# Regrouping of the attention transposes and the last weighting on the tensor engine, with the matching Scalar and Vector steps

A Trainium2 kernel in raw Bass, reviewed for correctness before it was run.

## The reference

~~~python
import jax, jax.numpy as jnp
from jax import lax
import numpy as np
D_MODEL = 1024
BATCH = 1
SEQ = 2048
DEPTH = 1
CHUNK = 64
ROPE_THETA = 10000.0
EPS = 1e-6
NEG_INF = -1e30
ATT_HEAD_DIM = 64
ATT_WIDTH = D_MODEL // 2
ATT_HEADS = ATT_WIDTH // ATT_HEAD_DIM
ATT_KV_HEADS = ATT_HEADS // 4
ATT_GROUP = ATT_HEADS // ATT_KV_HEADS
KV_WIDTH = ATT_KV_HEADS * ATT_HEAD_DIM
WINDOW = 128
WINDOW_CHUNKS = WINDOW // CHUNK
WIN_KEYS = WINDOW_CHUNKS * CHUNK
HGRN_WIDTH = D_MODEL - ATT_WIDTH
HGRN_EXPAND = 128
HGRN_HEADS = HGRN_WIDTH // HGRN_EXPAND
HGRN_HEAD_K = HGRN_EXPAND
HGRN_HEAD_V = HGRN_WIDTH // HGRN_HEADS
D_MIX = ATT_WIDTH + HGRN_WIDTH
_IN_SIZES = (ATT_WIDTH, KV_WIDTH, KV_WIDTH, ATT_WIDTH,
             HGRN_WIDTH, HGRN_WIDTH, HGRN_WIDTH, HGRN_WIDTH)
P_IN = int(sum(_IN_SIZES))
SPLIT_POINTS = tuple(int(v) for v in np.cumsum(_IN_SIZES)[:-1])
kernel_name = "hybrid_swa_sink_hgrn2_block"
def rmsnorm(x, w):
    xf = x.astype(jnp.float32)
    y = xf * lax.rsqrt(jnp.mean(xf * xf, axis=-1, keepdims=True) + EPS) * w.astype(jnp.float32)
    return y.astype(x.dtype)
def rope(x, pos):
    half = x.shape[-1] // 2
    inv = ROPE_THETA ** (-jnp.arange(half, dtype=jnp.float32) / half)
    ang = pos.astype(jnp.float32)[:, None] * inv[None, :]
    cos = jnp.cos(ang)[None, :, None, :]
    sin = jnp.sin(ang)[None, :, None, :]
    xf = x.astype(jnp.float32)
    x1, x2 = xf[..., :half], xf[..., half:]
    out = jnp.concatenate([x1 * cos - x2 * sin, x2 * cos + x1 * sin], axis=-1)
    return out.astype(x.dtype)
def _shift_chunks(t, j, nc):
    if j == 0:
        return t
    pad = ((0, 0), (j, 0)) + ((0, 0),) * (t.ndim - 2)
    return jnp.pad(t, pad)[:, :nc]
def sliding_window_sink_attention(q, k, v, sinks):
    B, S = q.shape[0], q.shape[1]
    nc = S // CHUNK
    qc = q.reshape(B, nc, CHUNK, ATT_KV_HEADS, ATT_GROUP, ATT_HEAD_DIM)
    kc = k.reshape(B, nc, CHUNK, ATT_KV_HEADS, ATT_HEAD_DIM)
    vc = v.reshape(B, nc, CHUNK, ATT_KV_HEADS, ATT_HEAD_DIM)
    order = range(WINDOW_CHUNKS - 1, -1, -1)
    kb = jnp.concatenate([_shift_chunks(kc, j, nc) for j in order], axis=2)
    vb = jnp.concatenate([_shift_chunks(vc, j, nc) for j in order], axis=2)
    src_chunk = (jnp.arange(nc)[:, None] - (WINDOW_CHUNKS - 1)
                 + jnp.arange(WIN_KEYS)[None, :] // CHUNK)
    valid = src_chunk >= 0
    scale = ATT_HEAD_DIM ** -0.5
    s = jnp.einsum('bclhgd,bcmhd->bchglm', qc, kb).astype(jnp.float32) * scale
    s = jnp.where(valid[None, :, None, None, None, :], s, NEG_INF)
    sink = sinks.astype(jnp.float32).reshape(1, 1, ATT_KV_HEADS, ATT_GROUP, 1, 1)
    sink = jnp.broadcast_to(sink, s.shape[:-1] + (1,))
    p = jax.nn.softmax(jnp.concatenate([s, sink], axis=-1), axis=-1)[..., :-1]
    o = jnp.einsum('bchglm,bcmhd->bclhgd', p.astype(v.dtype), vb)
    return o.reshape(B, S, ATT_WIDTH)
def hgrn2_chunkwise(q, f_logit, i, lb):
    B, S = q.shape[0], q.shape[1]
    nc = S // CHUNK
    f32 = jnp.float32
    f = lb[None, None] + (1.0 - lb[None, None]) * jax.nn.sigmoid(f_logit.astype(f32))
    log_f = jnp.log(f)
    kk = 1.0 - f
    qf = q.astype(f32).reshape(B, nc, CHUNK, HGRN_HEADS, HGRN_HEAD_K)
    kf = kk.reshape(B, nc, CHUNK, HGRN_HEADS, HGRN_HEAD_K)
    vf = i.astype(f32).reshape(B, nc, CHUNK, HGRN_HEADS, HGRN_HEAD_V)
    G = jnp.cumsum(log_f.reshape(B, nc, CHUNK, HGRN_HEADS, HGRN_HEAD_K), axis=2)
    q_dec = qf * jnp.exp(G)
    k_dec = kf * jnp.exp(-G)
    causal = jnp.tril(jnp.ones((CHUNK, CHUNK), dtype=bool))
    A = jnp.einsum('bclhk,bcmhk->bchlm', q_dec, k_dec)
    A = jnp.where(causal[None, None, None], A, 0.0)
    o_intra = jnp.einsum('bchlm,bcmhv->bclhv', A, vf)
    G_last = G[:, :, -1]
    k_to_end = kf * jnp.exp(G_last[:, :, None] - G)
    U = jnp.einsum('bclhk,bclhv->bchkv', k_to_end, vf)
    decay = jnp.exp(G_last)
    def step(state, inp):
        d, u = inp
        return d[..., None] * state + u, state
    S0 = jnp.zeros((B, HGRN_HEADS, HGRN_HEAD_K, HGRN_HEAD_V), f32)
    _, S_prev = lax.scan(step, S0, (jnp.moveaxis(decay, 1, 0), jnp.moveaxis(U, 1, 0)))
    S_prev = jnp.moveaxis(S_prev, 0, 1)
    o_inter = jnp.einsum('bclhk,bchkv->bclhv', q_dec, S_prev)
    o = (o_intra + o_inter).reshape(B, S, HGRN_HEADS, HGRN_HEAD_V)
    return o.astype(q.dtype)
def setup_inputs(seed: int = 0) -> dict:
    key = jax.random.key(seed)
    ks = jax.random.split(key, 8)
    x = jax.random.normal(ks[0], (BATCH, SEQ, D_MODEL), jnp.float32)
    w_norm_pre = 1.0 + 0.01 * jax.random.normal(ks[1], (DEPTH, D_MODEL), jnp.float32)
    w_in = jax.random.normal(ks[2], (DEPTH, D_MODEL, P_IN), jnp.float32) * D_MODEL ** -0.5
    attn_sinks = 0.5 * jax.random.normal(ks[3], (DEPTH, ATT_HEADS), jnp.float32)
    hgrn_lb = 0.1 * jax.random.normal(ks[4], (DEPTH + 1, HGRN_WIDTH), jnp.float32)
    hgrn_norm = 1.0 + 0.01 * jax.random.normal(ks[5], (DEPTH, HGRN_HEAD_V), jnp.float32)
    w_out = jax.random.normal(ks[6], (DEPTH, D_MIX, D_MODEL), jnp.float32) * D_MIX ** -0.5
    w_norm_post = 1.0 + 0.01 * jax.random.normal(ks[7], (DEPTH, D_MODEL), jnp.float32)
    return {"x": x, "w_norm_pre": w_norm_pre, "w_in": w_in, "attn_sinks": attn_sinks,
            "hgrn_lb": hgrn_lb, "hgrn_norm": hgrn_norm, "w_out": w_out,
            "w_norm_post": w_norm_post}
def reference(x, w_norm_pre, w_in, attn_sinks, hgrn_lb, hgrn_norm, w_out, w_norm_post):
    B, S = x.shape[0], x.shape[1]
    pos = jnp.arange(S, dtype=jnp.int32)
    lb_all = jnp.cumsum(jax.nn.softmax(hgrn_lb.astype(jnp.float32), axis=0), axis=0)
    for l in range(DEPTH):
        h = rmsnorm(x, w_norm_pre[l])
        proj = h @ w_in[l]
        q_a, k_a, v_a, z_a, q_r, f_r, i_r, z_r = jnp.split(proj, SPLIT_POINTS, axis=-1)
        q_a = rope(q_a.reshape(B, S, ATT_HEADS, ATT_HEAD_DIM), pos)
        k_a = rope(k_a.reshape(B, S, ATT_KV_HEADS, ATT_HEAD_DIM), pos)
        v_a = v_a.reshape(B, S, ATT_KV_HEADS, ATT_HEAD_DIM)
        o_a = sliding_window_sink_attention(q_a, k_a, v_a, attn_sinks[l]) * jax.nn.silu(z_a)
        lb = lb_all[l].reshape(HGRN_HEADS, HGRN_HEAD_K)
        o_r = hgrn2_chunkwise(q_r.reshape(B, S, HGRN_HEADS, HGRN_HEAD_K),
                              f_r.reshape(B, S, HGRN_HEADS, HGRN_HEAD_K),
                              i_r.reshape(B, S, HGRN_HEADS, HGRN_HEAD_V), lb)
        o_r = rmsnorm(o_r, hgrn_norm[l]).reshape(B, S, HGRN_WIDTH) * jax.nn.silu(z_r)
        y = jnp.concatenate([o_a, o_r], axis=-1) @ w_out[l]
        x = x + rmsnorm(y, w_norm_post[l])
    return x
_drawn_inputs = setup_inputs
def setup_inputs(seed=0):
    import zlib
    import numpy as np
    out = dict(_drawn_inputs(seed))
    spreads = {}
    factors = {'w_norm_pre': 3.397, 'attn_sinks': 64.0, 'hgrn_norm': 37.797, 'w_norm_post': 46.243}
    for name, (base, spread) in spreads.items():
        noise = np.random.default_rng([zlib.crc32(name.encode()), seed]).standard_normal(out[name].shape)
        drawn = base * np.exp(spread * noise) if base else spread * noise
        out[name] = __import__('jax').numpy.asarray(drawn.astype(out[name].dtype))
    for name, factor in factors.items():
        out[name] = (out[name] * factor).astype(out[name].dtype)
    return out
~~~

## The kernel before

This version passed the check below.

Parts that the change does not touch are left out, as marked.

~~~python
import math
from contextlib import ExitStack
import numpy as np
import concourse.bass as bass
from concourse import mybir
FP32 = mybir.dt.float32
FP32R = mybir.dt.float32r
INT32 = mybir.dt.int32
ALU = mybir.AluOpType
ACT = mybir.ActivationFunctionType
AX = mybir.AxisListType
P = 128
SEQ, D_MODEL = 2048, 1024
N = 512
TILES = SEQ // N
KT = D_MODEL // P
CHUNK = 64
CHUNKS = N // CHUNK
PAIRS = N // P
HEADS = 4
QT = 4
EPS = 1e-6
NEG_INF = -1e30
SCALE = 0.125
ROPE_THETA = 10000.0
K_TILE, V_TILE = 0, 1
Q0, Z0 = 2, 2 + QT
H0 = Z0 + QT
OUT0 = H0 + 4 * HEADS
WT = OUT0 + KT
ROPE_TILES = [K_TILE] + [Q0 + j for j in range(QT)]
RAW_SLOTS = 4
SPLIT_SLOT = [s for r in (4, 4, 4, 4, 4, 4, 4, 3, 3) for s in range(r)]
SPLIT_SLOT = SPLIT_SLOT * (TILES - 1) + [w % 4 for w in range(WT)]
assert len(SPLIT_SLOT) == TILES * WT and OUT0 == 26
SCORES0 = Z0 + 2
PAIR0 = H0 + 3
XSQ = [s for s in range(PAIR0 + 3, OUT0) if (s - 1 - H0) % 4 != 0][:KT]
MIXA = {SCORES0 + CHUNKS + 4: (0, 1), SCORES0 + CHUNKS + 5: (2, 3)}
H_PARTS = {OUT0 + 1: (0, 1, 2), OUT0 + 2: (3, 4, 5), OUT0 + 3: (6, 7)}
XSUM = 2
V_TURN = 4
LAST = [(b, k) for ks in (range(KT - 2), range(KT - 2, KT)) for b in (0, 1) for k in ks] + [(b, k) for b in (2, 3) for k in range(KT)]
def forget(h):
    return H0 + 4 * h
def query(h):
    return H0 + 4 * h + 1
def value(h):
    return H0 + 4 * h + 2
def gate(h):
    return H0 + 4 * h + 3
def out_step(h):
    return gate(h) + (4 if h < HEADS - 1 else 2)
def before(i):
    return next((j for j in range(i - 1, -1, -1) if SPLIT_SLOT[j] == SPLIT_SLOT[i]), None)
def split_at(s):
    return [w for w in (s + 2, s + 3) if w - s == (2 if w % WT in (0, 1, 2, 31, 32, 33) else 3)]
def splits(t, s):
    return [t * WT + w for w in split_at(s) if 2 < t * WT + w < FRESH]
LATE = 6
FRESH = WT + LATE
DVE_LOW = range(3, FRESH)
FIRST_SPLIT = 2
ENTRY = [(w, k - lag, part) for first, last in ((0, 4), (4, 6), (6, 8)) for w in (K_TILE, V_TILE)
         for k in range(first, last + 1) for lag, part in ((0, 0), (1, 1), (1, 2)) if first <= k - lag < last]
Y_POOL = (0, 2)
FILL = {1: 1, 2: 2}
class Count:
    def __init__(self, sem, per_tile):
        self.sem, self.per_tile = sem, per_tile
    def start(self, engine):
        engine.sem_inc(self.sem, self.per_tile)
    def after(self, tile, i):
        assert -self.per_tile <= i < self.per_tile
        return tile * self.per_tile + (self.per_tile + i + 1)
def hybrid_block(nc, x, x_rows, weights, cos, sin, vectors, w_post, squares, out, kept):
    ctx = ExitStack()
    with ctx:
        def sb(name, shape, dt=FP32):
            return ctx.enter_context(nc.sbuf_tensor(name, [P] + shape, dt))
        def sem(name):
            return ctx.enter_context(nc.semaphore(name))
        x_in = sb("x_in", [KT, N])
        h_hi, h_lo = sb("h_hi", [KT, N], FP32R), sb("h_lo", [KT, N], FP32R)
        mix_hi, mix_lo = sb("mix_hi", [KT, N], FP32R), sb("mix_lo", [KT, N], FP32R)
        w_raw = sb("w_raw", [RAW_SLOTS, KT, P])
        w_hi, w_lo = (sb(n, [max(SPLIT_SLOT) + 1, KT, P], FP32R) for n in ("w_hi", "w_lo"))
        q_gate = sb("q_gate", [2 * QT, N])
        queries = q_gate[:, 0:QT, :].rearrange("p q n -> p (q n)").rearrange(
            "p (h c j n) -> p h c j n", h=2, c=CHUNKS, j=2)
        k_t = sb("k_t", [2, PAIRS + 1, CHUNK])
        k_slots = k_t[:, :, :, :].rearrange("p s i n -> p (s i) n")
        v_t = sb("v_t", [N])
        cos_t, sin_t = sb("cos_t", [N]), sb("sin_t", [N])
        f_a, f_b, f_c, f_d = (sb(f"f_{c}", [N]) for c in "abcd")
        g_a, g_b = sb("g_a", [N]), sb("g_b", [N])
        q_even, k_mid = sb("q_even", [N]), sb("k_mid", [N])
        q_mid = (q_even, v_t)
        v_r, z_r, h_mix = sb("v_r", [N]), sb("z_r", [N]), sb("h_mix", [N])
        probs = sb("probs", [8, P])
        probs_t = sb("probs_t", [8, P])
        v_win = sb("v_win", [CHUNKS, P])
        kv_tok = sb("kv_tok", [2, N])
        a_t = sb("a_t", [N])
        carry = sb("carry", [HEADS, P])
        read_state = sb("read_state", [PAIRS, P])
        x_sq, x_acc, x_scale = sb("x_sq", [N]), sb("x_acc", [N]), sb("x_scale", [N])
        reset = sb("reset", [N])
        ones_r = sb("ones_r", [P], FP32R)
        ones = ones_r[:, :].bitcast(FP32)
        sq_in = sb("sq_in", [2, P])
        ident = sq_in[:, 0, :]
        causal = sq_in[:, 1, :].bitcast(INT32)
        w_post_t = sb("w_post_t", [2, N])
        vec = sb("vec", [KT + 1 + 2 * HEADS + 8])
        w_pre, w_head = vec[:, 0:KT], vec[:, KT:KT + 1]
# ... lines 117 to 132 left out
        bank = [ctx.enter_context(nc.psum_tensor(f"bank{i}", [P, N], FP32)) for i in range(4)]
        head_b = bank[3]
        score_b, turn_b = (ctx.enter_context(nc.psum_tensor(n, [P, 2, N], FP32)) for n in ("score_b", "turn_b"))
# ... lines 136 to 305 left out
        def _(pe):
# ... lines 307 to 329 left out
            def scores(t, q):
# ... lines 331 to 335 left out
                for h in range(HEADS):
                    if gate(h) + 1 == SCORES0 + 2 * q:
                        pe.wait_ge(kv_ready.sem, kv_ready.after(t, h))
                for odd in range(2):
                    for hp in range(2):
                        for g in range(2):
                            half = slice(64 * g, 64 * g + 64)
                            mm = pe.matmul(score_b[:, g, pair(2 * odd + hp)],
                                           queries[half, hp, 2 * q + odd, :, :].rearrange("p j n -> p (j n)"),
                                           k_slots[half, q:q + PAIRS + odd + 1:PAIRS + odd, :], start=True, stop=True)
                mm.then_inc(scored.sem, 1)
            def turn(t, q):
                pe.wait_ge(gated.sem, gated.after(t, q - 1))
                pe.wait_ge(p_normed.sem, p_normed.after(t, q))
                for b in range(8):
                    for j in range(2):
                        half = slice(64 * j, 64 * j + 64)
                        mm = pe.transpose(turn_b[:, j, chunk(b)], probs[half, b, :], ident[half, half])
                mm.then_inc(turned.sem, 1)
            def weigh(t, q):
                pe.wait_ge(p_turned.sem, p_turned.after(t, q))
                if q == 0:
                    pe.wait_ge(v_win_ready.sem, v_win_ready.after(t, 0))
                for odd in range(2):
                    for g in range(2):
                        i = 4 * g + 2 * odd
                        mm = pe.matmul(att_o[64 * g:64 * g + 64, 2 * P * odd:2 * P * (odd + 1)], v_win[:, 2 * q + odd, 64 * g:64 * g + 64],
                                       probs_t[:, i:i + 2, :].rearrange("p h n -> p (h n)"), start=True, stop=True)
                mm.then_inc(weighed.sem, 1)
            def turn_values(t):
                pe.wait_ge(tile_read.sem, tile_read.after(t, V_TILE))
                pe.wait_ge(y_read.sem, y_read.after(t, -2))
                for p in range(PAIRS):
                    mm = pe.transpose(value_b[:, pair(p)], v_t[:, pair(p)], ident)
                mm.then_inc(values_turned.sem, 1)
            def head_scores(t, h):
                pe.wait_ge(k_mid_done.sem, k_mid_done.after(t, h))
                pe.wait_ge(tile_read.sem, tile_read.after(t, value(h)))
                pe.wait_ge(m_sub.sem, m_sub.after(t, PAIRS - 1 if gate(h) >= SCORES0 + CHUNKS else (gate(h) - SCORES0) // 2))
                pe.wait_ge(o_rstd.sem, o_rstd.after(t, h - 2))
                for a, src in enumerate((k_mid, v_r)):
                    for p in range(PAIRS):
                        for j in range(2):
                            half = slice(64 * j, 64 * j + 64)
                            mm = pe.transpose(score_b[:, j, chunk(PAIRS * a + p)], src[half, pair(p)], ident[half, half])
                mm.then_inc(kv_turned.sem, 1)
                if t + 1 < TILES or h == 0:
                    pe.wait_ge(carried.sem, carried.after(t, h - 1))
                else:
                    pe.wait_ge(state_done.sem, state_done.after(t, h - 1))
                for p in range(PAIRS):
                    mm = pe.matmul(head_b[:, pair(p)], k_mid[:, pair(p)], q_mid[h % 2][:, pair(p)], start=True, stop=True)
                mm.then_inc(a_done.sem, 1)
            def head_states(t, h):
                pe.wait_ge(kv_ready.sem, kv_ready.after(t, h))
                pe.wait_ge(a_masked.sem, a_masked.after(t, h))
                for p in range(state_pairs(t)):
                    mm = pe.matmul(head_b[:, pair(p)], kv_tok[:, 0, pair(p)], kv_tok[:, 1, pair(p)], start=True, stop=True)
                mm.then_inc(u_done.sem, 1)
            def head_out(t, h):
                pe.wait_ge(state_done.sem, state_done.after(t, h))
                pe.wait_ge(o_gated.sem, o_gated.after(t, h - 1))
                for p in range(PAIRS):
                    empty = t == 0 and p == 0
                    mm = pe.matmul(out_b[:, pair(p)], kv_tok[:, 1, pair(p)], a_t[:, pair(p)],
                                   start=True, stop=empty, skip_group_check=True)
                    if not empty:
                        mm = pe.matmul(out_b[:, pair(p)], read_state[:, p, :], q_mid[h % 2][:, pair(p)],
                                       start=False, stop=True, skip_group_check=True)
                mm.then_inc(o_done.sem, 1)
            def head_sum(t, h):
                pe.wait_ge(o_low.sem, o_low.after(t, h))
                pe.matmul(score_b[:, 1, :], ones_r[:, :], o_sq_hi, start=True, stop=False, skip_group_check=True)
                pe.matmul(score_b[:, 1, :], ones_r[:, :], o_sq_lo, start=False, stop=True,
                          skip_group_check=True).then_inc(o_summed.sem, 1)
            def between(t, w, m):
                q, odd = divmod(w - SCORES0, 2)
                if w == XSUM and m == (0 if t else 16):
                    pe.wait_ge(stored[1], 32)
                    sum_x(t)
                if w == V_TURN and m == 12:
                    turn_values(t)
                if m == 4 and not odd:
                    if 0 <= q < PAIRS:
                        scores(t, q)
                    if 1 <= q <= PAIRS:
                        turn(t, q - 1)
                for h in range(HEADS):
                    if w == out_step(h) and m == (12 if h < HEADS - 1 else 16):
                        head_out(t, h)
                    if w == gate(h) and m == 12:
                        head_scores(t, h)
                    if h and w == gate(h) + 1 and m == 16:
                        head_states(t, h)
                    if w == out_step(h) + 1 and m == (16 if h < HEADS - 1 else 18):
                        head_sum(t, h)
                if m == 20 and not odd and 1 <= q <= PAIRS:
                    weigh(t, q - 1)
                if w == gate(0) + 1 and m == 20:
                    head_states(t, 0)
            pe.wait_ge(dve_setup, 1)
            for i in range(6):
                pe.matmul(head_b[:, 0:P], ones, ones, start=True, stop=True)
            for t in range(TILES):
                if t == 0:
                    for w, k, part in ENTRY:
                        if k == 0 and part == 0:
                            pe.wait_ge(y_read.sem, y_read.after(0, (2, 3)[w] - 8))
                            pe.wait_ge(hi_half[w], 1)
                        if k == 0 and part == 1:
                            pe.wait_ge(lo_half[w], 1)
                        if k == KT // 2 and part == 0:
                            pe.wait_ge(hi_split.sem, hi_split.after(0, w))
                        if k == KT // 2 and part == 1:
                            wait_split(pe, 0, w)
                        if w == K_TILE and part == 0:
                            for i in range(FILL.get(k, 0)):
                                pe.matmul(head_b[:, 0:P], ones, ones, start=True, stop=True)
                        if part == 0:
                            pe.wait_ge(h_hi_done.sem, h_hi_done.after(0, k))
                        if part == 2:
                            pe.wait_ge(h_lo_done.sem, h_lo_done.after(0, k))
                        products(t, w, 3 * k + part, 3 * k + part == 3 * KT - 1)
                for w in range(0 if t else V_TILE + 1, OUT0):
                    wait_split(pe, t, w)
                    if w < 4:
                        pe.wait_ge(y_read.sem, y_read.after(t, (2, 3, 1, 7)[w] - 8))
                    else:
                        pe.wait_ge(tile_read.sem, tile_read.after(t, w - (4 if w <= query(0) + 3 else 3)))
                    for m in range(3 * KT):
                        if w == 0 and m % 3 == 0:
                            pe.wait_ge(h_lo_done.sem, h_lo_done.after(t, m // 3))
                        between(t, w, m)
                        products(t, w, m, m == 3 * KT - 1)
                pe.wait_ge(mixa_lo.sem, mixa_lo.after(t, QT - 1))
                pe.wait_ge(kv_ready.sem, kv_ready.after(t, HEADS - 1))
                order = [(2 * w + i, b) for w in range(3) for b in range(4) for i in range(2)] + [(KT - 2, b) for b in range(4)]
                step = 3 * (KT - 1)
                for i, (k, b) in enumerate(order):
                    for part in range(3):
                        between(t, OUT0 + (3 * i + part) // step, (3 * i + part) % step)
                        if part == 0 and i % 8 == 0:
                            wait_split(pe, t, OUT0 + i // 8)
                        if part == 0 and k == 0 and b:
                            pe.wait_ge(tile_read.sem, tile_read.after(t, OUT0 - 4 + b))
                        if part == 0 and i % 8 == 0 and k == KT - 2:
                            pe.wait_ge(mixh_lo.sem, mixh_lo.after(t, HEADS - 2))
                        mm = out_product(t, 0, k, b, part)
                    if i % 8 == 7:
                        mm.then_inc(tile_done.sem, 1)
                pe.wait_ge(mixh_lo.sem, mixh_lo.after(t, HEADS - 1))
                for b in range(4):
                    for part in range(3):
                        mm = out_product(t, 0, KT - 1, b, part)
                if t + 1 < TILES:
                    for w in range(4):
                        wait_split(pe, t, OUT0 + 4 + w)
                        for b in range(4):
                            for k in (2 * w, 2 * w + 1):
                                for part in range(3):
                                    mm = out_product(t, 1, k, b, part)
                        if w < 3:
                            mm.then_inc(tile_done.sem, 1)
                else:
                    for b, k in LAST:
                        if b == 0 and k % 2 == 0:
                            wait_split(pe, t, OUT0 + 4 + k // 2)
                        for part in range(3):
                            out_product(t, 1, k, b, part)
        @block.scalar
        def _(act):
# ... lines 507 to 576 left out
            for t in range(TILES):
                links[0] = 0
                for s in range(WT):
                    q, odd = divmod(s - SCORES0, 2)
                    h, kind = divmod(s - 1 - H0, 4) if H0 < s <= OUT0 else (0, None)
                    z = s - 1 - Z0 if 0 <= s - 1 - Z0 < QT else None
# ... lines 583 to 590 left out
                    if s - 1 in ROPE_TILES:
# ... lines 592 to 598 left out
                        copy.then_inc(swapped.sem, 1)
                    if z is not None:
                        gate_first(t, z)
                    if kind == 0:
                        act.wait_ge(tile_read.sem, tile_read.after(t, forget(h)))
                        log1p_exp(t, f_b[:, :], f_a[:, :]).then_inc(f_ln.sem, 1)
                    if not odd and 1 <= q <= PAIRS:
                        act.wait_ge(turned.sem, turned.after(t, q - 1))
                        act.activation(probs_t[:, :, :].rearrange("p b (j n) -> p j b n", j=2),
# ... lines 608 to 616 left out
                    for head in range(HEADS):
                        if s == gate(head):
                            act.wait_ge(kv_turned.sem, kv_turned.after(t, head))
                            act.activation(kv_tok[:, :, :].rearrange("p a (b j n) -> p j (a b) n", j=2, n=CHUNK),
                                           score_b[:, :, :].rearrange("p j (b n) -> p j b n", n=CHUNK), ACT.Copy).then_inc(kv_ready.sem, 1)
                    if z is not None:
                        gate_second(t, z)
                    if kind == 0:
# ... lines 625 to 628 left out
                    for head in range(HEADS):
                        if s == out_step(head) + 2:
                            act.wait_ge(head_mixed.sem, head_mixed.after(t, head))
                            act.activation(mix_hi[:, QT + head, :], h_mix[:, :], ACT.Copy).then_inc(mixh_hi.sem, 1)
                    for i in splits(t, s) if s > K_TILE + 1 or s + t == 0 else ():
                        split_hi(i)
                    if not odd and 0 <= q < PAIRS:
                        exp_scores(t, q)
                    if kind == 0:
                        act.wait_ge(f_gate.sem, f_gate.after(t, h))
                        act.activation(f_b[:, :], f_b[:, :], ACT.Ln).then_inc(f_log.sem, 1)
                    for head in range(HEADS):
                        if s == out_step(head):
                            act.wait_ge(o_done.sem, o_done.after(t, head))
                            act.activation(o_sq_hi, out_b, ACT.Square)
                            act.activation(o_sq[:, :], out_b, ACT.Square).then_inc(o_squared.sem, 1)
                        if s == out_step(head) + 1:
                            act.wait_ge(o_summed.sem, o_summed.after(t, head))
                            rstd(t, score_b[:, 1, :], o_scale[:, :], P).then_inc(o_rstd.sem, 1)
                    if s == V_TURN + 1:
                        turned_v = by_pair(value_b)
                        act.wait_ge(values_turned.sem, values_turned.after(t, 0))
# ... lines 651 to 679 left out
        def _(dve):
# ... lines 681 to 814 left out
                        last = dve.reduce_max(top[:, :].rearrange("p (g c h) -> p g c h", g=2, c=2)[:, :, c, :],
                                              by_chunk(src)[:, :, c, :, keys], axis=AX.X)
                    then(t, last)
                else:
                    then(t, dve.reduce_max(top[:, :], src, axis=AX.X))
                then(t, dve.tensor_tensor(s_max[:, :], top[:, :], sink8[:, :], ALU.max))
                dve.tensor_tensor(sink_d[:, :], sink8[:, :], s_max[:, :], ALU.subtract)
                dve.wait_ge(turned.sem, turned.after(t, q - 1))
                if t == 0 and q == 0:
                    for c, keys in ((0, slice(0, CHUNK)), (1, slice(0, P))):
                        last = dve.tensor_tensor(by_chunk(probs[:, :, :])[:, :, c, :, keys], by_chunk(src)[:, :, c, :, keys],
                                                 by_chunk(wide(s_max[:, :]))[:, :, c, :, keys], ALU.subtract)
                else:
                    last = dve.tensor_tensor(probs[:, :, :], src, wide(s_max[:, :]), ALU.subtract)
                last.then_inc(m_sub.sem, 1)
            def softmax_sums(t, q):
                dve.wait_ge(p_exp.sem, p_exp.after(t, q))
                then(t, dve.reduce_sum(s_sum[:, :], probs[:, :, :], axis=AX.X))
                then(t, dve.tensor_tensor(s_sum[:, :], s_sum[:, :], sink_d[:, :], ALU.add))
                then(t, dve.reciprocal(s_inv[:, :], s_sum[:, :]))
                dve.tensor_tensor(probs[:, :, :], probs[:, :, :], s_inv[:, :].unsqueeze(2).broadcast_to([P, 8, P]),
                                  ALU.mult).then_inc(p_normed.sem, 1)
            def copy_y(t, half, b):
                dve.wait_ge(y_squared.sem, y_squared.after(t, 4 * half + b))
                dve.tensor_tensor(q_gate[:, 2 * b + half, :], y_bank[half][b][:, :], w_post_t[:, half, :], ALU.mult).then_inc(y_read.sem, 1)
            for t in range(TILES):
                links[0] = 0
                for s in range(WT):
                    q, odd = divmod(s - SCORES0, 2)
                    h_of, kind = divmod(s - 1 - H0, 4) if H0 < s <= OUT0 else (0, None)
                    if kind == 3:
                        mask_head(t, h_of)
                    if s - 2 in ROPE_TILES:
                        rope_turn(t, ROPE_TILES.index(s - 2))
                    if 0 <= s - 1 - Z0 < QT:
                        gate_scale(t, s - 1, s - 1 - Z0)
                    if kind == 3:
                        gate_scale(t, gate(h_of), QT + h_of)
                    if kind == 0:
                        dve.wait_ge(tile_done.sem, tile_done.after(t, forget(h_of)))
                        dve.wait_ge(k_mid_done.sem, k_mid_done.after(t, h_of - 1))
                        dve.wait_ge(roped.sem, roped.after(t, QT))
                        dve.tensor_tensor(f_b[:, :], acc(forget(h_of))[:, :], x_scale[:, :], ALU.mult).then_inc(tile_read.sem, 1)
                    if s - 1 == V_TILE:
                        dve.wait_ge(tile_done.sem, tile_done.after(t, V_TILE))
                        dve.tensor_tensor(v_t[:, :], acc(V_TILE)[:, :], x_scale[:, :], ALU.mult).then_inc(tile_read.sem, 1)
                    for h in range(HEADS):
                        if s == out_step(h) + 1:
                            gate_head(t, h)
                        if s == out_step(h) + 2:
                            mix_head(t, h)
                            if h == HEADS - 1:
                                dve.wait_ge(mixh_hi.sem, mixh_hi.after(t, h))
                                dve.tensor_tensor(mix_lo[:, KT - 1, :], h_mix[:, :], mix_hi[:, KT - 1, :], ALU.subtract).then_inc(mixh_lo.sem, 1)
                    if kind == 2:
                        dve.wait_ge(tile_done.sem, tile_done.after(t, query(h_of)))
                        dve.wait_ge(o_done.sem, o_done.after(t, h_of - 2))
                        dve.wait_ge(f_d_scaled.sem, f_d_scaled.after(t, h_of))
                        dve.tensor_tensor(q_mid[h_of % 2][:, :], acc(query(h_of))[:, :], f_d[:, :], ALU.mult).then_inc(tile_read.sem, 1)
                        dve.wait_ge(head_mixed.sem, head_mixed.after(t, h_of - 2))
                        dve.wait_ge(tile_done.sem, tile_done.after(t, value(h_of)))
                        dve.tensor_tensor(v_r[:, :], acc(value(h_of))[:, :], x_scale[:, :], ALU.mult).then_inc(tile_read.sem, 1)
                        then(t, dve.tensor_tensor(to_next[:, :], to_end[:, h_of % 2, 0:PAIRS - 1], to_mid[:, h_of % 2, 1:], ALU.mult))
                    for k in H_PARTS.get(s, ()) if t + 1 < TILES else ():
                        low_h(t + 1, k)
                    if not odd and 0 <= q < PAIRS:
                        softmax_first(t, q)
                    if odd and 0 <= q < PAIRS:
                        softmax_sums(t, q)
                    if 0 <= s - 1 - Z0 < QT:
                        gate_first(t, s - 1 - Z0)
                    if kind == 0:
                        dve.wait_ge(f_ln.sem, f_ln.after(t, h_of))
                        dve.scalar_tensor_tensor(f_a[:, :], f_b[:, :], 0.0, f_a[:, :], ALU.min, ALU.subtract).then_inc(f_arg.sem, 1)
                    if odd and 1 <= q <= PAIRS:
                        gates = q_gate[:, QT:, pair(q - 1)].rearrange("p j (c n) -> p j c n", c=2)
                        dve.wait_ge(weighed.sem, weighed.after(t, q - 1))
                        if q == 1:
                            dve.wait_ge(gate_done.sem, gate_done.after(t, QT - 1))
                        dve.tensor_tensor(gates, att_o.rearrange("p (c j n) -> p j c n", c=2, j=QT), gates,
                                          ALU.mult).then_inc(gated.sem, 1)
                    for h in range(HEADS):
                        if s == out_step(h) - 1 and h < HEADS - 1:
                            carry_head(t, h)
                    if kind == 1:
                        dve.wait_ge(f_exp.sem, f_exp.after(t, h_of))
                        dve.wait_ge(a_done.sem, a_done.after(t, h_of - 1))
                        dve.tensor_tensor(k_mid[:, :], f_a[:, :], f_b[:, :], ALU.mult).then_inc(k_mid_done.sem, 1)
                        dve.tensor_tensor(f_d[:, :], f_d[:, :], x_scale[:, :], ALU.mult).then_inc(f_d_scaled.sem, 1)
                    if kind == 3:
                        gate_first(t, QT + h_of)
                    if 0 <= s - 1 - Z0 < QT:
                        dve.wait_ge(stored[1], t * 48 + 32)
                        gate_second(t, s - 1 - Z0, q_gate[:, s - 1 - Z0 + QT, :])
                    if kind == 0:
                        dve.wait_ge(f_sig.sem, f_sig.after(t, h_of))
                        then(t, dve.tensor_scalar(f_b[:, :], f_a[:, :], lb_rest[:, h_of:h_of + 1], lb[:, h_of:h_of + 1],
                                                  ALU.mult, ALU.add))
                        dve.tensor_scalar(f_a[:, :], f_b[:, :], -1.0, 1.0, ALU.mult, ALU.add).then_inc(f_gate.sem, 1)
                    if kind == 3:
                        gate_second(t, QT + h_of, z_r[:, :])
                        if h_of == HEADS - 1:
                            carry_head(t, h_of)
                    if odd and q == PAIRS:
                        dve.tensor_copy(k_t[:, 0, PAIRS, :], k_t[:, 1, PAIRS - 1, :])
                        dve.tensor_copy(v_win[64:128, 0, :], v_win[64:128, CHUNKS - 1, :])
                    if kind == 0:
                        dve.wait_ge(f_log.sem, f_log.after(t, h_of))
                        then(t, dve.tensor_tensor_scan(f_c[:, :], reset[:, :], f_b[:, :], 0.0, ALU.mult, ALU.add))
                        then(t, dve.tensor_copy(g_mid[:, :], by_pair(f_c[:, :])[:, :, CHUNK - 1]))
                        dve.tensor_tensor(by_pair(f_c[:, :]), by_pair(f_c[:, :]), g_mid[:, :].unsqueeze(2).broadcast_to([P, PAIRS, P]),
                                          ALU.subtract).then_inc(f_scan.sem, 1)
                    for i in splits(t, s):
                        if i in DVE_LOW:
                            split_lo(i)
                    if s == OUT0 + 4:
                        for b in range(4):
                            copy_y(t, 0, b)
                        dve.tensor_scalar(y_bias[:, :], y_sq[:, 0:4], 1.0 / D_MODEL, EPS, ALU.mult, ALU.add).then_inc(y_biased.sem, 1)
                for b in range(4):
                    copy_y(t, 1, b)
                    if b == 0:
                        dve.wait_ge(res_loaded, t * 32 + 32)
                    dve.wait_ge(y_rstd.sem, y_rstd.after(t, b))
                    dve.wait_ge(y_read.sem, y_read.after(t, 4 + b))
                    for half in range(b in Y_POOL, 2):
                        y = q_gate[:, 2 * b + half, :]
                        dve.scalar_tensor_tensor(y, y, y_scale[:, b:b + 1], x_in[:, 2 * b + half, :], ALU.mult, ALU.add).then_inc(finished.sem, 1)
            assert links[0] == dve_step.per_tile - HEADS, links[0]
        @block.gpsimd
        def _(pool):
            for c in (lo_split, o_low, mixa_lo, mixh_lo, x_added,
                      y_scaled, finished_pool):
                c.start(pool)
            def split_lo(i):
                pool.wait_ge(hi_split.sem, hi_split.after(0, 0) + i)
                if i in (DVE_LOW.start, DVE_LOW.stop):
                    pool.wait_ge(lo_split.sem, lo_split.after(0, 0) + i - 1)
                s = SPLIT_SLOT[i]
                pool.tensor_tensor(w_lo[:, s, :, :], w_raw[:, i % RAW_SLOTS, :, :], w_hi[:, s, :, :], ALU.subtract).then_inc(lo_split.sem, 1)
            def add_x(tile, k):
                pool.wait_ge(x_squared.sem, x_squared.after(tile, k))
                pool.wait_ge(x_added.sem, x_added.after(tile, k - 2))
                pool.tensor_tensor(x_acc[:, :], x_acc[:, :], x_sq[:, :], ALU.add).then_inc(x_added.sem, 1)
            pool.memset(carry[:, :, :], 0.0)
            pool.memset(k_t[:, 0, PAIRS, :], 0.0)
            pool.memset(v_win[:, 0, :], 0.0)
            pool.memset(a_t[:, :], 0.0)
            pool.memset(probs[:, :, :].rearrange("p (g c h) m -> p g c h m", g=2, c=2)[:, :, 0, :, CHUNK:], NEG_INF).then_inc(pool_setup, 1)
            pool.wait_ge(lo_split.sem, lo_split.after(0, 2))
            for t in range(TILES):
                for s in range(WT):
                    q, odd = divmod(s - SCORES0, 2)
                    h_of, kind = divmod(s - 1 - H0, 4) if H0 < s <= OUT0 else (0, None)
                    for h in range(HEADS):
                        if s == out_step(h) + 1:
                            pool.wait_ge(o_squared.sem, o_squared.after(t, h))
                            pool.tensor_tensor(o_sq_lo, o_sq[:, :], o_sq_hi, ALU.subtract).then_inc(o_low.sem, 1)
                    if s - 1 in XSQ[1:] and t + 1 < TILES:
                        add_x(t + 1, XSQ.index(s - 1))
                    for j in MIXA.get(s - 1, ()):
                        pool.wait_ge(mixa_hi.sem, mixa_hi.after(t, j))
                        pool.tensor_tensor(mix_lo[:, j, :], q_gate[:, QT + j, :], mix_hi[:, j, :], ALU.subtract).then_inc(mixa_lo.sem, 1)
                    for h in range(HEADS):
                        if s == out_step(h) + 3 and h < HEADS - 1:
                            pool.wait_ge(mixh_hi.sem, mixh_hi.after(t, h))
                            pool.tensor_tensor(mix_lo[:, QT + h, :], h_mix[:, :], mix_hi[:, QT + h, :],
                                               ALU.subtract).then_inc(mixh_lo.sem, 1)
                    for i in splits(t, s):
                        if i not in DVE_LOW:
                            split_lo(i)
                pool.wait_ge(y_read.sem, y_read.after(t, 3))
                pool.wait_ge(res_loaded, t * 32 + 32)
                for b in Y_POOL:
                    y = q_gate[:, 2 * b, :]
                    pool.wait_ge(y_rstd.sem, y_rstd.after(t, b))
                    pool.tensor_tensor(y, y, y_scale[:, b:b + 1].broadcast_to([P, N]), ALU.mult).then_inc(y_scaled.sem, 1)
                    pool.wait_ge(y_scaled.sem, y_scaled.after(t, b // 2))
# ... lines 993 to 1014 left out
def kernel(x, w_norm_pre, w_in, attn_sinks, hgrn_lb, hgrn_norm, w_out, w_norm_post):
# ... lines 1016 to 1034 left out
    aps = [nc.dram_tensor(name, a.shape, FP32, kind="ExternalInput").ap() for name, a in arrays.items()]
    out = nc.dram_tensor("out", (SEQ, D_MODEL), FP32, kind="ExternalOutput").ap()
    kept = [nc.dram_tensor(f"kept_{part}", (WT * P, KT * P), FP32, kind="Internal").ap() for part in ("hi", "lo")]
# ... lines 1038 to 1041 left out
~~~

## The change

The change gathers the small attention matmuls into fewer breaks in the projection stream. The value transposes move from the middle of step 4 to the break that already holds `scores(t, 0)`. The last pair's `weigh` moves from step 16 to the break at step 17 that holds `head_out(t, 0)` and `head_scores(t, 1)`. The Vector engine's last gating and the carry-over copies of keys and values move one step later to follow it.

~~~diff
--- before.py
+++ after.py
@@ -38,9 +38,9 @@
 XSQ = [s for s in range(PAIR0 + 3, OUT0) if (s - 1 - H0) % 4 != 0][:KT]
 MIXA = {SCORES0 + CHUNKS + 4: (0, 1), SCORES0 + CHUNKS + 5: (2, 3)}
 H_PARTS = {OUT0 + 1: (0, 1, 2), OUT0 + 2: (3, 4, 5), OUT0 + 3: (6, 7)}
 XSUM = 2
-V_TURN = 4
+V_TURN = SCORES0
 LAST = [(b, k) for ks in (range(KT - 2), range(KT - 2, KT)) for b in (0, 1) for k in ks] + [(b, k) for b in (2, 3) for k in range(KT)]
 def forget(h):
     return H0 + 4 * h
 def query(h):
@@ -412,15 +412,17 @@
                 q, odd = divmod(w - SCORES0, 2)
                 if w == XSUM and m == (0 if t else 16):
                     pe.wait_ge(stored[1], 32)
                     sum_x(t)
-                if w == V_TURN and m == 12:
+                if w == V_TURN and m == 4:
                     turn_values(t)
                 if m == 4 and not odd:
                     if 0 <= q < PAIRS:
                         scores(t, q)
                     if 1 <= q <= PAIRS:
                         turn(t, q - 1)
+                if w == out_step(0) and m == 12:
+                    weigh(t, PAIRS - 1)
                 for h in range(HEADS):
                     if w == out_step(h) and m == (12 if h < HEADS - 1 else 16):
                         head_out(t, h)
                     if w == gate(h) and m == 12:
@@ -428,9 +430,9 @@
                     if h and w == gate(h) + 1 and m == 16:
                         head_states(t, h)
                     if w == out_step(h) + 1 and m == (16 if h < HEADS - 1 else 18):
                         head_sum(t, h)
-                if m == 20 and not odd and 1 <= q <= PAIRS:
+                if m == 20 and not odd and 1 <= q < PAIRS:
                     weigh(t, q - 1)
                 if w == gate(0) + 1 and m == 20:
                     head_states(t, 0)
             pe.wait_ge(dve_setup, 1)
@@ -885,9 +887,11 @@
                         gate_first(t, s - 1 - Z0)
                     if kind == 0:
                         dve.wait_ge(f_ln.sem, f_ln.after(t, h_of))
                         dve.scalar_tensor_tensor(f_a[:, :], f_b[:, :], 0.0, f_a[:, :], ALU.min, ALU.subtract).then_inc(f_arg.sem, 1)
-                    if odd and 1 <= q <= PAIRS:
+                    if s == SCORES0 + 2 * PAIRS + 2:
+                        q = PAIRS
+                    if odd and 1 <= q < PAIRS or s == SCORES0 + 2 * PAIRS + 2:
                         gates = q_gate[:, QT:, pair(q - 1)].rearrange("p j (c n) -> p j c n", c=2)
                         dve.wait_ge(weighed.sem, weighed.after(t, q - 1))
                         if q == 1:
                             dve.wait_ge(gate_done.sem, gate_done.after(t, QT - 1))
@@ -914,9 +918,9 @@
                     if kind == 3:
                         gate_second(t, QT + h_of, z_r[:, :])
                         if h_of == HEADS - 1:
                             carry_head(t, h_of)
-                    if odd and q == PAIRS:
+                    if s == SCORES0 + 2 * PAIRS + 2:
                         dve.tensor_copy(k_t[:, 0, PAIRS, :], k_t[:, 1, PAIRS - 1, :])
                         dve.tensor_copy(v_win[64:128, 0, :], v_win[64:128, CHUNKS - 1, :])
                     if kind == 0:
                         dve.wait_ge(f_log.sem, f_log.after(t, h_of))
~~~

## The check

The check is the build for the chip, then a run in the instruction-level simulator with its race detector on. The run must end, and the outputs must be finite and agree with the reference within bounds. The ways it can end:

A. it passes
B. a data race: two accesses to the same memory (SBUF, PSUM or DRAM) that nothing orders, a PSUM bank conflict among them
C. a semaphore race: a wait that different increments can meet, or an increment or clear that is not ordered with a wait and can change what the wait sees
D. deadlock or hang: instructions wait on each other for ever, whether the build finds the cycle, the simulator stops, or the run times out
E. NaN or inf turns up in an output or on the way
F. wrong values: finite, but they differ from the reference by more than the check allows
G. a read of memory that was never written or still holds another tile's data, or an access out of bounds
H. the build refuses the kernel: no space, an operand or instruction that the hardware rules do not allow, or a check of the builder such as low-precision accumulation
I. the chip stops the program with an error

## The review, before the run

Numbers used: `Z0`=6, `SCORES0`=8, `H0`=10, `OUT0`=26, `out_step(0)`=`gate(1)`=17, `PAIRS`=4.

**Counts.**
- `weigh` runs for q=0,1,2 at w=10,12,14, m=20, and for q=3 at w=17, m=12. That is four `weighed` increments per tile, in the old order.
- `gated` increments at s=11,13,15,18, still four. At s=18 `divmod(10, 2)` gives (5, 0), and `q = PAIRS` corrects it. Nothing later in that trip uses q wrongly.
- `values_turned` still increments once per tile, and the ACT copy moves with `V_TURN + 1` to s=9.

**Late weigh.** `weigh(t, 3)` waits for `p_turned(3)` (ACT s=16) and stands before `head_out(t, 0)` in the same `between` call. The turn bank that `out_b` appears to reuse is therefore still evacuated first. `probs_t` is next rewritten only after a later `turned`, which follows this weigh on PE. Safe.

**Late gating.** At DVE s=18, `gate_head(t, 0)` comes before the gating and depends on PE w=17, m=12. PE waits for `gated(3)` only in the next tile's `turn`. The Pool side of `MIXA` is at s=21 and 22, so a cycle is unlikely, although the ACT side is not shown.

**Carry copies.** Both copies follow the wait on `weighed(3)`, so the reads of `k_t` and `v_win` are finished. The next tile's ACT write of `v_win` is behind `values_turned`. That is behind `tile_read(V_TILE)` on DVE, which comes after the copies. Safe.

**v_t.** It doubles as `q_mid[1]`, rewritten at s=17 after `tile_done(query(1))`. PE is then past w=8. Safe.

**value_b (least trust).** Its definition is not shown. PSUM has eight banks, as the Trainium skill's PSUM page states. `bank` takes four, `score_b` two and `turn_b` two, so `value_b` must alias one of these.
- The accumulator banks are excluded. In the old code step 5 reused the V tile's bank after only `tile_read(1)`, and the other three were in use.
- The wait `y_read.after(t, -2)` points to `y_bank[1][2]`, most plausibly half of `turn_b`.

If it lies in `score_b`, `scores(t, 0)` overwrites it directly after `turn_values`, before ACT has copied it.

If it lies in `turn_b`, `turn(t, 0)` at w=10, m=4 overwrites both halves. Its visible waits are `gated.after(t, -1)`, which is the previous tile, and `p_normed.after(t, 0)`. The chain behind `p_normed(0)` is DVE `softmax_sums` at s=9, then `p_exp(0)`, then ACT `exp_scores(t, 0)` at s=8.

Formerly the ACT copy at s=5 preceded that exp in program order, so `p_normed(0)` covered it. Now the copy is at s=9, after the exp, and is not covered.

The copy also follows ACT's `gate_second(t, 2)`, which by its pairing needs DVE's `gate_first(t, 2)`. DVE issues that after `softmax_sums(t, 0)`. The copy then comes after `p_normed(0)`, not before it.

Other PE waits before the overwrite do not close the gap:
- `tile_read` 5 and 6 come from earlier steps.
- The split for w=10 is made at s=7, or is loaded in later tiles.
- The score bank reuse in `scores(t, 1)` needs only `m_sub(0)`.
- `v_win_ready` is awaited in `weigh(t, 0)` at m=20, which is after the turn at m=4.

Only about one projection step of PE work separates the ACT read from the PE write, and no semaphore does. A happens-before detector should report it. The hidden lines of `scores` could hold a saving wait, but the explicit `v_win_ready` wait in `weigh` suggests they do not.

**Numerics, shapes, space.** Operands and layouts are unchanged. No new allocation or uninitialised read appears.

Chances: A 0.18, B 0.72, C 0.01, D 0.03, E 0.01, F 0.03, G 0.01, H 0.005, I 0.005.

Forecast: B

## The result

The version failed with a data race.

~~~text
PsumBankConflict: PSUM bank conflict (core 0): Activation READ(turn_b) and the earlier PE WRITE(turn_b) both use PSUM bank 7, partitions 0-31, and nothing orders them: the earlier instruction is PE instruction #276 and engine Activation is only synchronized with PE instructions through #238. Two engines may not access one 2048-byte PSUM bank within the same 32-partition quadrant at the same time, reads included and whether or not their bytes overlap (here partitions 0-127 on PE and 0-63 on Activation): the bank is one single-ported RAM per partition and the hardware does not arbitrate. On trn2 the NEFF runs to completion and NRT reports TRAINIUM_NC_ERROR_TYPE_PSUM_COLLISION (NRT_EXEC_COMPLETED_WITH_ERR, code 1004), a colliding read can return corrupted data and a colliding Activation or DVE write is mostly dropped; measured for every pairing of a PE write, an Activation read or write and a DVE read or write in one block, clean across quadrants and across banks. Order the two with a semaphore wait, or put them on different banks. (neuron-cc's scheduler fences such pairs, in a pass concourse does not run; Tile serializes the accesses to each PSUM bank.)
Prior Instruction I-1054 :  PE Matmult out=[dt.float32@turn_b_set+512:[[1024, 128], [1, 64]]] in=[dt.float32@sq_in_set+16448:[[256, 64], [1, 64]], dt.float32@probs_set+65536:[[1024, 64], [1, 128]]] start_tensor_calc=True stop_tensor_calc=True is_transpose=True tile_size=(64, 128) tile_position=(64, 0) 
Current Instruction I-5748 : ACT Activation wait:S[values_turned]>=2 out=[dt.float32@v_win_set:[[1024, 64], [256, 4], [1, 128]]] in=[dt.float32@turn_b_set+512:[[1024, 64], [1, 512]], 0, 1, 0] func=ActivationFunctionType.Copy 
~~~

## The repair

A later version passed the same check. Against the failing version:

~~~diff
--- before.py
+++ after.py
@@ -341,27 +341,27 @@
                         for g in range(2):
                             half = slice(64 * g, 64 * g + 64)
                             mm = pe.matmul(score_b[:, g, pair(2 * odd + hp)],
                                            queries[half, hp, 2 * q + odd, :, :].rearrange("p j n -> p (j n)"),
                                            k_slots[half, q:q + PAIRS + odd + 1:PAIRS + odd, :], start=True, stop=True)
                 mm.then_inc(scored.sem, 1)
             def turn(t, q):
                 pe.wait_ge(gated.sem, gated.after(t, q - 1))
                 pe.wait_ge(p_normed.sem, p_normed.after(t, q))
+                if q == 0:
+                    pe.wait_ge(v_win_ready.sem, v_win_ready.after(t, 0))
                 for b in range(8):
                     for j in range(2):
                         half = slice(64 * j, 64 * j + 64)
                         mm = pe.transpose(turn_b[:, j, chunk(b)], probs[half, b, :], ident[half, half])
                 mm.then_inc(turned.sem, 1)
             def weigh(t, q):
                 pe.wait_ge(p_turned.sem, p_turned.after(t, q))
-                if q == 0:
-                    pe.wait_ge(v_win_ready.sem, v_win_ready.after(t, 0))
                 for odd in range(2):
                     for g in range(2):
                         i = 4 * g + 2 * odd
                         mm = pe.matmul(att_o[64 * g:64 * g + 64, 2 * P * odd:2 * P * (odd + 1)], v_win[:, 2 * q + odd, 64 * g:64 * g + 64],
                                        probs_t[:, i:i + 2, :].rearrange("p h n -> p (h n)"), start=True, stop=True)
                 mm.then_inc(weighed.sem, 1)
             def turn_values(t):
                 pe.wait_ge(tile_read.sem, tile_read.after(t, V_TILE))
                 pe.wait_ge(y_read.sem, y_read.after(t, -2))
~~~

## Which parts matter

Each of these was run through the same check:

- only the part of the repair at lines 350 to 350 (from `for b in range(8):`) of the failing version: passed the check
- only the part of the repair at lines 357 to 358 (from `if q == 0:`) of the failing version: failed with a data race, as before

## Why

**The fault.** The move of the value transposes (`V_TURN = SCORES0` and `m == 4`) is the cause. The Scalar engine's copy out of `value_b` follows at `s == V_TURN + 1`, so it went from step 5 to step 9. The guard that protected the bank did not move with it.

`value_b` is defined in lines left out, but the message places it. The Activation instruction waits on `values_turned`, writes `v_win` and reads `turn_b_set+512`. One partition of `turn_b` holds 2 × 512 elements, so the read is the second half, bank 7. It shares that bank with `turn`, which writes `turn_b[:, j, chunk(b)]`.

The PE instruction named is such a write. Its output offset +512 gives j = 1 and chunk 0. Its input offset 65536 is 64 partitions of 1024 elements, so it is `probs[half, 0, :]` with the upper half.

**Which trip.** `turn_values` increments once per tile. With `per_tile` 1, `after(0, 0)` is 0 + 1 + 0 + 1 = 2, the value in the message, so the read is tile 0's copy at s = 9. The write belongs to `turn(0, 0)`, at w = 8 + 2 = 10, m = 4. Every later `turn` stands behind `weigh(0, 0)` on PE, which waits on `v_win_ready`.

**Why nothing orders them.** `turn(0, 0)` waits on `gated.after(t, q - 1)`, which for q = 0 concerns the previous tile, and on `p_normed.after(t, 0)`. `p_normed(0)` comes from `softmax_sums` at Vector step 9, which waits on `p_exp(0)`, produced by `exp_scores(t, q)` at Scalar step 8.

In the version before, the copy at Scalar step 5 stood ahead of that exp in the same program, so the chain covered it. After the change, the copy at step 9 stands behind the exp. In the lines shown, `v_win_ready` is awaited only in `weigh(t, 0)`, at m = 20, sixteen products after the transposes at m = 4. When the read issued, PE had already issued instruction #276, while Activation was synchronized with PE only through #238.

**The repair.** It adds the q = 0 wait on `v_win_ready` to `turn`, ahead of the first transpose, and deletes it from `weigh`. The added wait alone passed the check. The deletion alone failed with the same race. So the insertion is the whole cure.

It is a real ordering. `v_win_ready` is the signal `weigh` already trusted for a filled `v_win`, and the Activation in the message fills part of `v_win` (64 partitions, four of the eight chunk slots) out of `value_b`. The deletion is a clean-up, since `turn(t, 0)` precedes `weigh(t, 0)` on PE and its wait covers both.

The late `weigh(t, 3)`, the late gating and the later carry-over copies are unchanged by the repair. They had nothing to do with the failure.

**Not settled.** The report shows one conflict, in tile 0, so no run shows the later tiles racing. The code gives them the same order. The instruction that increments `v_win_ready` is in lines left out. Putting `V_TURN` back to 4 with m = 12 while keeping the rest should also cure it (not run).

## On a chip

Yes, it can do harm. The Trainium skill's PSUM page says that a TensorE write and a ScalarE access to one bank and quadrant at the same time raise a collision error at the end of the run (status 1004), mostly with wrong data for the reader, and the tool message agrees. By the code, even without a simultaneous access, a `turn` that finishes first leaves softmax weights in `value_b`, and the copy would carry them into `v_win`; no run on a chip is shown.

## The review in hindsight

The review named the fault and chose the right letter. The deciding step was to follow `p_normed(0)` back to its source and compare places in the Scalar program: "Now the copy is at s=9, after the exp, and is not covered." It also saw that the `v_win_ready` wait came at m=20, after the transposes at m=4, and that wait is the one the repair put ahead of the transposes.

It could not see where `value_b` lies. From `y_read.after(t, -2)` it judged half of `turn_b` most plausible, and the message's operand confirms it.

One sentence is loose: "Only about one projection step of PE work separates the ACT read from the PE write". It suggests that the read normally comes first by a small margin. In the run the PE write was the earlier of the two. The review's own remark that the copy follows Vector work standing after `softmax_sums(t, 0)` already pointed that way.

## What to carry to other kernels

When a step moves along an engine's program, list every later access that was ordered only because the step used to stand before some signal. If the step now stands behind that signal, a wait on the signal no longer covers it. For a PSUM bank with two uses, check that the second writer's wait goes back, directly or through other engines, to the completion of the first reader's instruction or of a later engine instruction behind it, and that the wait stands before the second writer's first write. A wait further down, at the consumer of the copied data, does not protect the bank the data was read from against writes that stand ahead of that wait.
